# A change to a kernel

A Trainium2 kernel in raw Bass. Each change is traced through the code before it is run; then its result is given, and at the end why.

## The inputs

From the reference program:

~~~python
D_MODEL = 2048
BATCH = 1
SEQ = 256
DEPTH = 1
CHUNK = 64
N_MEM = 256
POOL_WINDOWS = (2, 4, 8, 16)
POOL_GROUPS = len(POOL_WINDOWS)
POOL_WIDTH = D_MODEL
POOL_GROUP_DIM = POOL_WIDTH // POOL_GROUPS
SSD_EXPAND = 2
SSD_INNER = SSD_EXPAND * D_MODEL
SSD_HEAD_DIM = 64
SSD_HEADS = SSD_INNER // SSD_HEAD_DIM
SSD_GROUPS = 8
SSD_STATE = 128
SSD_CONV = 4
SSD_CONV_DIM = SSD_INNER + 2 * SSD_GROUPS * SSD_STATE
N_BRANCH = 2
IN_COLS = POOL_WIDTH + SSD_INNER + SSD_CONV_DIM + SSD_HEADS + N_BRANCH * D_MODEL
X_HEADS = 4
X_HEAD_DIM = 128
X_WIDTH = X_HEADS * X_HEAD_DIM
D_FF = 5632
EPS = 1e-6
kernel_name = "hybrid_pool_ssd_macaron_sandwich_block"
~~~

The reference program's inputs, by name, type and shape:

~~~text
x: float32 [1, 256, 2048]
mem: float32 [1, 256, 2048]
ffn1_pre_g: float32 [1, 2048]
ffn1_w1: float32 [1, 2048, 5632]
ffn1_w3: float32 [1, 2048, 5632]
ffn1_w2: float32 [1, 5632, 2048]
ffn1_post_g: float32 [1, 2048]
mix_pre_g: float32 [1, 2048]
w_in: float32 [1, 2048, 16448]
b_gate: float32 [1, 4096]
pool_w: float32 [1, 4, 512, 512]
pool_scale: float32 [1, 2048]
w_pool_out: float32 [1, 2048, 2048]
conv_w: float32 [1, 4, 6144]
conv_b: float32 [1, 6144]
dt_bias: float32 [1, 64]
a_log: float32 [1, 64]
d_skip: float32 [1, 64]
ssd_norm_g: float32 [1, 4096]
w_ssd_out: float32 [1, 4096, 2048]
w_mix_out: float32 [1, 2048, 2048]
mix_post_g: float32 [1, 2048]
xattn_pre_g: float32 [1, 2048]
mem_norm_g: float32 [1, 2048]
w_q: float32 [1, 2048, 512]
w_k: float32 [1, 2048, 512]
w_v: float32 [1, 2048, 512]
w_xo: float32 [1, 512, 2048]
xattn_post_g: float32 [1, 2048]
ffn2_pre_g: float32 [1, 2048]
ffn2_w1: float32 [1, 2048, 5632]
ffn2_w3: float32 [1, 2048, 5632]
ffn2_w2: float32 [1, 5632, 2048]
ffn2_post_g: float32 [1, 2048]
~~~

## The kernel

This version passes the check below. Parts that the changes do not touch are left out, as marked.

~~~python
from contextlib import ExitStack
import concourse.bass as bass
from concourse import mybir
ALU = mybir.AluOpType
ACT = mybir.ActivationFunctionType
F32 = mybir.dt.float32
F32R = mybir.dt.float32r
BF16 = mybir.dt.bfloat16
AX = mybir.AxisListType
P = 128
RING = 4
AHEAD = 3
CK = 2
NCOL = 512
EPS = 1e-6
# ... lines 16 to 18 left out
X_HEADS = 4
KB = 1024
BASE = 16512
def hybrid_block(nc, x, mem, ffn1_pre_g, ffn1_w1, ffn1_w3, ffn1_w2, ffn1_post_g, mix_pre_g, w_in, b_gate,
# ... lines 23 to 26 left out
    _, S, D = x.shape
    DFF = ffn1_w1.shape[2]
    INNER = w_ssd_out.shape[1]
    CONV = conv_w.shape[2]
    HEADS = dt_bias.shape[1]
    GROUPS = (CONV - INNER) // 2 // P
    HPG = HEADS // GROUPS
    T = S // P
    KD = D // P
    M = NCOL // P
    NJ = D // NCOL
    NP = DFF // NCOL
    CD = KD // CK
# ... lines 40 to 83 left out
    def first(name):
        return jobs[name][1]
    def end(name):
        return jobs[name][1] + jobs[name][2]
    def slot(name):
        return jobs[name][0] % 2
# ... lines 90 to 94 left out
    areas = {0: [], 1: []}
    for q in range(4):
        areas[q % 2].append(("pre0", q))
# ... lines 98 to 103 stand in the diff
    areas[0] += [("merged", j) for j in range(NJ)] + [("mem", q) for q in range(4)]
    for q in range(4):
        areas[q % 2].append(("pre2", q))
# ... lines 107 to 111 left out
    def use(k, name):
        return areas[k].index(name) + 1
# ... lines 114 to 117 left out
    with ExitStack() as ctx:
        def at(name, kb, shape, dt=F32):
            return nc.alloc_sbuf_tensor_at(name, shape, dt, offset=BASE + int(kb * KB))
# ... lines 121 to 123 left out
        res = at("res", 48, [P, T, D])
        uh = at("uh", 64, [P, KD, S], F32R)
        ul = at("ul", 80, [P, KD, S], F32R)
        hidh = at("hidh", 96, [P, DFF // P, S], F32R)
        hidl = at("hidl", 140, [P, DFF // P, S], F32R)
        silu_g = at("silu_g", 184, [P, T, NCOL])
        hid = at("hid", 188, [P, T, NCOL])
        F = at("F", 184, [P, T, D])
# ... lines 132 to 135 left out
        pool_x = at("pool_x", 148, [P, M, S])
        win_a = at("win_a", 152, [P, M, S])
        win_b = at("win_b", 156, [P, M, S])
# ... lines 139 to 144 stand in the diff
        cT = at("cT", 144, [P, M, S])
        E = at("E", 140, [P, HPG, 3 * P])
        csb = at("csb", 152, [P, HPG, T, P])
        xc = at("xc", 160, [P, M, S])
        X = at("X", 164, [P, T, NCOL])
# ... lines 150 to 158 stand in the diff
        dtb_bc = at("dtb_bc", 172, [P, HEADS])
        alog_bc = at("alog_bc", 172.25, [P, HEADS])
        dt_rows = at("dt_rows", 172.5, [HEADS, S])
        ynh = at("ynh", 128, [P, INNER // P, S], F32R)
        ynl = at("ynl", 96, [P, INNER // P, S], F32R)
        sig_b = at("sig_b", 160, [P, T, D])
# ... lines 165 to 169 left out
        V = at("V", 148, [P, T, NCOL])
        qT = at("qT", 152, [P, M, S])
        prob = at("prob", 156, [P, T, X_HEADS, S])
# ... lines 173 to 175 left out
        smax = at("smax", 180, [P, 4, T * X_HEADS])
        row_bc = at("row_bc", 200, [P, 2, NCOL])
        d_bc = at("d_bc", 204, [P, HEADS])
        ident = at("ident", 204.5, [P, P])
        tri = at("tri", 205, [P, P])
# ... lines 181 to 193 stand in the diff
        A = ctx.enter_context(nc.psum_tensor("A", [P, 2, T, NCOL], F32))
        def tok(s):
            return J[:, s]
        def feat(s):
            return J[:, s].rearrange("p t (a n) -> p (t a) n", n=S)
        def area(k):
            return A[:, k].rearrange("p t (a n) -> p (t a) n", n=S)
        cs_dram = nc.dram_tensor("cs_dram", [T, HEADS, P], F32).ap()
        def sem(name):
            return ctx.enter_context(nc.semaphore(name))
# ... lines 204 to 208 left out
        evacuated = [sem("evacuated0"), sem("evacuated1")]
        row_loaded = [sem("row_loaded0"), sem("row_loaded1")]
        t_ready = [sem("t_ready0"), sem("t_ready1")]
        t_high = [sem("t_high0"), sem("t_high1")]
        t_moved = [sem("t_moved0"), sem("t_moved1")]
# ... lines 214 to 220 left out
        res_ready = sem("res_ready")
        res_squares = sem("res_squares")
        var_ready = sem("var_ready")
        root_ready = sem("root_ready")
        normed = sem("normed")
        step = sem("step")
        mix_loaded = sem("mix_loaded")
        pooled_ready = sem("pooled_ready")
# ... lines 229 to 231 left out
        gate_biased = sem("gate_biased")
        gate_ready = sem("gate_ready")
        dt_step = sem("dt_step")
        dt_func = sem("dt_func")
# ... lines 236 to 253 left out
        max_ready = sem("max_ready")
# ... lines 255 to 401 left out
        def _(pe):
# ... lines 403 to 413 left out
            def token_chunks(name, xh, xl, ks, last_k, i=None, per=0, before=None):
                o = tok(slot(name))
                for k in ks:
# ... lines 417 to 419 left out
                    for kk in range(CK):
                        for t in range(T):
# ... lines 422 to 424 left out
                            mm = nc.tensor.matmul(o[:, t], a, wl[:, r, kk], start=False,
                                                  stop=(k == last_k and kk == CK - 1))
                    mm.then_inc(used, 1)
            def feature_chunks(name, xh, xl, ks, last_k, i=None, per=0, before=None):
                o = feat(slot(name))
                for k in ks:
                    if before is not None:
                        before(k)
                    r = take(i, per)
                    for kk in range(CK):
                        a, b = xh[:, k * CK + kk], xl[:, k * CK + kk]
                        for m in range(M):
                            h, l = wh[:, r, kk, m * P:(m + 1) * P], wl[:, r, kk, m * P:(m + 1) * P]
                            nc.tensor.matmul(o[:, m], h, b, start=(k == 0 and kk == 0 and m % 2 == 0), stop=False,
                                             skip_group_check=True)
                            nc.tensor.matmul(o[:, m], h, a, start=False, stop=False, skip_group_check=True)
                            mm = nc.tensor.matmul(o[:, m], l, a, start=False,
                                                  stop=(k == last_k and kk == CK - 1), skip_group_check=True)
                    mm.then_inc(used, 1)
            def claim_area(k, name, i=None, per=1):
                n = use(k, name) - 1
                if n >= 1:
                    pe.wait_ge(t_moved[k], lin(n, i, per))
            def turn(k, src):
                o = area(k)
                for m in range(M):
# ... lines 451 to 467 stand in the diff
                        pe.wait_ge(x_loaded[q], 16)
                    else:
                        pe.wait_ge(res_ready, updates_before(n) + T * (q + 1))
                    claim_area(q % 2, (f"pre{n}", q))
                    turn(q % 2, res[:, :, q * NCOL:(q + 1) * NCOL])
            def pre_wait(n):
                def before(k):
                    if k % 2 == 0:
                        q = k // 2
                        pe.wait_ge(t_moved[q % 2], use(q % 2, (f"pre{n}", q)))
                return before
# ... lines 479 to 484 left out
            def ffn(f):
# ... lines 486 to 489 left out
                def pair(i=None):
# ... lines 491 to 495 left out
                    before = pre_wait(n) if i is None else None
# ... lines 497 to 513 left out
                with pe.Fori(0, NJ // 2) as i:
                    chunk[0] = first(("down", f, 0))
                    for o in range(2):
                        claim(("down", f, o), i)
                        token_chunks(("down", f, o), hidh, hidl, range(CF - 2), CF - 1, i, 2 * CF)
                        pe.wait_ge(t_moved[0], use(0, ("hidden", f, NP - 1)))
# ... lines 520 to 524 left out
            nc.tensor.transpose(J[:, 0, 0, 0:KD], rows[0:KD, 0, :], ident[0:KD, 0:KD]).then_inc(cols_ready, 1)
            turn_res(0, (1,))
# ... lines 527 to 536 stand in the diff
            wdh = wh[:, r].rearrange("p k n -> p (k n)").rearrange("p (k n) -> p k n", n=HEADS)
            wdl = wl[:, r].rearrange("p k n -> p (k n)").rearrange("p (k n) -> p k n", n=HEADS)
            for k in range(KD):
                nc.tensor.matmul(o, wdh[:, k], ul[:, k], start=(k == 0), stop=False)
                nc.tensor.matmul(o, wdh[:, k], uh[:, k], start=False, stop=False)
                mm = nc.tensor.matmul(o, wdl[:, k], uh[:, k], start=False, stop=(k == KD - 1))
            mm.then_inc(used, 1)
# ... lines 544 to 548 left out
            pe.wait_ge(evacuated[slot("dt")], moved("dt"))
# ... lines 550 to 577 left out
            def cb(half, pair):
                pe.wait_ge(bc_silu, 2 * half + 2)
                claim_area(1, ("cb", 2 * half + pair))
                for q in range(2):
                    m = 2 * pair + q
                    nc.tensor.matmul(A[:, 1, q, 0:S], bT[:, m, 0:P], cT[:, m, :], start=True, stop=True)
                    mm = nc.tensor.matmul(A[:, 1, q, S:S + P], bT[:, m, P:S], cT[:, m, P:S], start=True, stop=True)
# ... lines 585 to 596 left out
            def group(i=None):
# ... lines 598 to 621 left out
                for h in range(HPG):
# ... lines 623 to 625 left out
                    mm = nc.tensor.matmul(A[:, 1, 1, c], E[:, h, 2 * P:3 * P], Xdt[:, 1, c], start=False, stop=True)
# ... lines 627 to 648 left out
            for j in range(NJ):
                claim(("mix_out", j))
                if j == 0:
                    pe.wait_ge(t_moved[0], use(0, ("merged", NJ - 2)))
                for k in range(CD):
                    if j == 0 and k == 3:
                        turn_merged(NJ - 1)
                    if j == 0 and k == CD - 2:
                        pe.wait_ge(t_moved[0], use(0, ("merged", NJ - 1)))
                    if (j, k) in ((1, 3), (1, 6), (2, 1), (2, 4)):
                        q = ((1, 3), (1, 6), (2, 1), (2, 4)).index((j, k))
                        pe.wait_ge(mem_normed, T)
                        claim_area(0, ("mem", q))
                        turn(0, memx[:, :, q * NCOL:(q + 1) * NCOL])
                    token_chunks(("mix_out", j), uh, ul, range(k, k + 1), CD - 1)
# ... lines 664 to 674 stand in the diff
            pe.wait_ge(evacuated[slot("k")], moved("k"))
            pe.wait_ge(evacuated[slot("q")], moved("q"))
            for t in range(T):
                claim_area(t, f"score{t}")
                for h in range(X_HEADS):
                    mm = nc.tensor.matmul(area(t)[:, h], qT[:, h, t * P:(t + 1) * P], kT[:, h], start=True, stop=True)
                mm.then_inc(t_ready[t], 1)
            token_chunks("v", memh, meml, range(1, 7), CD - 1)
            pe.wait_ge(probs_scaled, T)
            for mt in range(T):
# ... lines 685 to 688 left out
                tr.then_inc(t_ready[mt], 1)
# ... lines 690 to 694 left out
            for h in range(X_HEADS):
                if h == X_HEADS // 2:
                    pe.wait_ge(evacuated[slot("v")], moved("v"))
                for mt in range(T):
                    mm = nc.tensor.matmul(feat(slot("attend"))[:, h], V[:, mt, h * P:(h + 1) * P], probT[:, mt, h],
# ... lines 700 to 712 left out
        def _(act):
            at_chunk = [0]
            act.dma_start(rows[0:KD, 0, :], ffn1_pre_g[0].rearrange("(b p) -> b p", p=P)).then_inc(first_row_loaded, 16)
            def advance(i=None, per=0):
                c = at_chunk[0] + AHEAD
                at_chunk[0] += 1
                if c < NCH:
                    r = c % RING
                    act.wait_ge(loaded[r], lin(16 * (c // RING + 1), i, 16 * per // RING))
                    if i is not None or c >= RING:
                        act.wait_ge(used, lin(c - RING + 1, i, per))
                    nc.scalar.activation(wh[:, r], raw[:, r], ACT.Copy).then_inc(high, 1)
            def to(n, i=None, per=0):
                assert at_chunk[0] <= n, (at_chunk[0], n)
                while at_chunk[0] < n:
                    advance(i, per)
            def done(i=None, per=0):
                act.wait_ge(used, lin(at_chunk[0], i, per))
# ... lines 731 to 733 left out
            roots = [0]
# ... lines 735 to 739 left out
            def next_root(ap=slice(0, T)):
                roots[0] += 1
                root(roots[0], None, ap)
# ... lines 743 to 747 left out
            def split_area(k, name, gain, dst):
                act.wait_ge(t_ready[k], use(k, name))
# ... lines 750 to 753 left out
            def pre_high(n, q):
                split_area(q % 2, (f"pre{n}", q), G_COL[f"pre{n}"] + q * M, uh[:, q * M:(q + 1) * M])
            def res_square(n, t):
                if n == 0:
                    for q in range(4):
                        act.wait_ge(x_loaded[q], 16)
# ... lines 760 to 776 stand in the diff
                first_splits(1)
                pre_high(n, 1)
                first_splits(2)
                advance()
                pre_high(n, 2)
                advance()
                pre_high(n, 3)
                advance()
                for t in range(T):
                    res_square(n, t)
                next_root()
            def ffn(f):
                def silu(i=None):
                    done(i, 2 * CD)
# ... lines 791 to 799 stand in the diff
                    dst = hidh[:, j * M:(j + 1) * M] if i is None else hidh[:, bass.ds(i * M, M)]
                    nc.scalar.activation(dst, area(0), ACT.Copy).then_inc(t_high[0], 1)
                c0 = first(("gate", f, 0))
# ... lines 803 to 818 left out
                if f == 0:
                    with act.Fori(0, NJ // 2) as i:
                        at_chunk[0] = d0
                        for o in range(2):
                            to(d0 + (o + 1) * CF, i, 2 * CF)
                            done(i, 2 * CF)
                            before = names[number(("down", f, o)) - 1]
                            act.wait_ge(evacuated[slot(before)], i + moved(before))
                            for t in range(T):
                                sq = nc.scalar.activation(A[:, 1, t], tok(slot(("down", f, o)))[:, t], ACT.Square,
                                                          accum_out=ssq_job[:, t, bass.ds(i * 2 + o, 1)])
# ... lines 830 to 837 left out
            fetch_root(0)
            act.wait_ge(cols_ready, 2)
# ... lines 840 to 864 stand in the diff
                    act.wait_ge(used, end(f"pw{g - 1}"))
                nc.scalar.activation(poolh[:], win_a[:], ACT.Copy).then_inc(pooled_high, 1)
            def pool_mixed(g):
                to(end(f"pw{g}"))
                done()
                for m in range(M):
                    c = PS_COL + g * M + m
                    a = nc.scalar.activation(mixh[:, g * M + m], feat(slot(f"pw{g}"))[:, m], ACT.Copy, scale=cols[:, c:c + 1])
# ... lines 873 to 887 stand in the diff
            def conv_silu(name, dst, n, i=None, per=0):
                act.wait_ge(evacuated[slot(name)], lin(moved(name), i, 1))
                nc.scalar.activation(dst, dst, ACT.Silu).then_inc(n, 1)
            pool_mixed(3)
            c0 = first(("gate_a", 0))
            with act.Fori(0, NJ) as j:
                at_chunk[0] = c0
                to(c0 + CD + 1, j, 2 * CD)
                act.wait_ge(gate_biased, j + 1)
                nc.scalar.activation(sig_a[:], sig_a[:], ACT.Sigmoid).then_inc(gate_ready, 1)
# ... lines 898 to 905 left out
            def finish_square(g0, i=None):
                act.wait_ge(gated, lin(g0 + 1, i, 1))
                for t in range(T):
                    sq = nc.scalar.activation(zs[:, t], yb[:, t], ACT.Square, accum_out=ssq_res[:, t:t + 1])
                sq.then_inc(y_squares, 1)
            def finish_z(g0, i=None):
# ... lines 912 to 918 stand in the diff
                    if i is None:
                        dst, sc = yn[:, g0 * M + m], cols[:, NG_COL + g0 * M + m:NG_COL + g0 * M + m + 1]
# ... lines 921 to 924 left out
                a.then_inc(t_moved[0], 1)
# ... lines 926 to 987 left out
            for t in range(T):
                if t >= 1:
                    act.wait_ge(mem_squares, t)
                nc.scalar.activation(mem_junk[:], memx[:, t], ACT.Square, accum_out=ssq_res[:, t:t + 1]).then_inc(mem_squares, 1)
# ... lines 992 to 999 left out
                    to(first(("mix_out", jj)) + k)
                    split_area(0, ("mem", q), G_COL["mem"] + q * M, memh[:, q * M:(q + 1) * M])
# ... lines 1002 to 1013 stand in the diff
            to(end("k"))
            done()
            nc.scalar.activation(kT[:], feat(slot("k")), ACT.Copy).then_inc(evacuated[slot("k")], 1)
            to(end("k") + 2)
            pre_high(2, 2)
            pre_high(2, 3)
            to(end("q"))
# ... lines 1021 to 1032 stand in the diff
            to(first("v") + 7)
            for mt in range(T):
                act.wait_ge(t_ready[mt], use(mt, f"probT{mt}"))
                nc.scalar.activation(probT[:, mt], area(mt), ACT.Copy).then_inc(t_moved[mt], 1)
            to(end("v"))
            done()
            nc.scalar.activation(V[:, :, 0:2 * P], tok(slot("v"))[:, :, 0:2 * P], ACT.Copy).then_inc(v_moved, 1)
            nc.scalar.activation(V[:, :, 2 * P:], tok(slot("v"))[:, :, 2 * P:], ACT.Copy).then_inc(evacuated[slot("v")], 1)
            for b in range(2):
                act.wait_ge(attended, b + 1)
                nc.scalar.activation(oh[:, 2 * b:2 * b + 2], feat(slot("attend"))[:, 2 * b:2 * b + 2], ACT.Copy).then_inc(o_high, 1)
# ... lines 1044 to 1055 left out
        def _(dve):
            at_chunk = [0]
            steps = [0]
            loop = [None, 0]
            def link(ins):
                steps[0] += 1
                ins.then_inc(step, 1)
                dve.wait_ge(step, lin(steps[0], *loop))
            def advance(i=None, per=0):
                c = at_chunk[0] + AHEAD
                at_chunk[0] += 1
                if c < NCH:
                    r = c % RING
                    dve.wait_ge(high, lin(c + 1, i, per))
                    nc.vector.tensor_tensor(wl[:, r], raw[:, r], wh[:, r].bitcast(F32), ALU.subtract).then_inc(low, 1)
            def to(n, i=None, per=0):
                assert at_chunk[0] <= n, (at_chunk[0], n)
                while at_chunk[0] < n:
                    advance(i, per)
            def done(i=None, per=0):
                dve.wait_ge(used, lin(at_chunk[0], i, per))
# ... lines 1077 to 1079 left out
            roots = [0]
            def inv_root(total, n_elem, ap=slice(0, T)):
                roots[0] += 1
                nc.vector.tensor_scalar(sv[:, ap], total, 1.0 / n_elem, EPS, ALU.mult, ALU.add).then_inc(var_ready, 1)
                dve.wait_ge(root_ready, roots[0])
                link(nc.vector.reciprocal(sr[:, ap], ss[:, ap]))
# ... lines 1086 to 1092 left out
            def gain_product(name, i, col):
                row_wait(name, i)
                nc.vector.tensor_tensor(F[:, :, col], tok(slot(name)),
                                        row_bc[:, slot(name)].unsqueeze(1).to_broadcast([P, T, NCOL]),
                                        ALU.mult).then_inc(evacuated[slot(name)], 1)
            def post_var(factor):
                link(nc.vector.tensor_reduce(ssum, ssq_job, AX.X, ALU.add))
                f = factor ** -2
                nc.vector.tensor_scalar(sv, ssum, f / D, f * EPS, ALU.mult, ALU.add).then_inc(var_ready, 1)
            def update(n, t, c):
                nc.vector.scalar_tensor_tensor(out=res[:, t, c], in0=F[:, t, c], scalar=sr[:, t:t + 1], in1=res[:, t, c],
                                               op0=ALU.mult, op1=ALU.add).then_inc(res_ready, 1)
            def post_norm(n, last_name, pause=lambda: None, between=lambda q: None):
                if n != 3:
                    dve.wait_ge(evacuated[slot(last_name)], moved(last_name))
                roots[0] += 1
                dve.wait_ge(root_ready, roots[0])
                link(nc.vector.reciprocal(sr, ss))
# ... lines 1111 to 1128 stand in the diff
                        dve.wait_ge(t_high[k], high_use(k, name) - 1 + m // 2)
                    l = nc.vector.scalar_tensor_tensor(out=dst[:, m], in0=area(k)[:, m], scalar=cols[:, gain + m:gain + m + 1],
                                                       in1=hi[:, m].bitcast(F32), op0=ALU.mult, op1=ALU.subtract)
# ... lines 1132 to 1148 stand in the diff
                        first_splits(q)
                        pre_low(n, q)
                    first_splits(2)
                advance()
                pre_low(n, 2)
                advance()
                pre_low(n, 3)
                if n == 0:
# ... lines 1157 to 1167 stand in the diff
                def hidden_low(i=None, j=0):
                    dve.wait_ge(t_high[0], lin(high_use(0, ("hidden", f, j)), i, 1))
                    sl = slice(j * M, (j + 1) * M) if i is None else bass.ds(i * M, M)
                    nc.vector.tensor_tensor(hidl[:, sl], area(0), hidh[:, sl].bitcast(F32), ALU.subtract).then_inc(t_moved[0], 1)
                def pair(i=None):
# ... lines 1173 to 1175 left out
                    if i is not None:
                        hidden_low(i - 1)
                    to(c0 + 2 * CD, i, 2 * CD)
# ... lines 1179 to 1185 stand in the diff
                with dve.Fori(1, NP) as j:
                    pair(j)
                at_chunk[0] = first(("down", f, 0))
# ... lines 1189 to 1197 left out
                else:
                    for j in range(NJ):
                        to(end(("down", f, j)))
                        gained(("down", f, j), 3 * NJ + j + 1, col=slice(j * NCOL, (j + 1) * NCOL),
                               last=0.5 if j == NJ - 1 else None)
            dve.wait_ge(cols_ready, 1)
# ... lines 1204 to 1214 stand in the diff
                dve.wait_ge(step, steps[0])
                src = pool_x
                for n in range(g + 1):
# ... lines 1218 to 1225 left out
                nc.vector.tensor_tensor(win_a[:], win_b[:], pool_x[:], ALU.subtract).then_inc(pooled_ready, 1)
# ... lines 1227 to 1229 left out
            def pool_mixed(g):
                to(end(f"pw{g}"))
                dve.wait_ge(pw_high, g + 1)
                for m in range(M):
                    c = PS_COL + g * M + m
                    l = nc.vector.scalar_tensor_tensor(out=mixl[:, g * M + m], in0=feat(slot(f"pw{g}"))[:, m],
                                                       scalar=cols[:, c:c + 1], in1=mixh[:, g * M + m].bitcast(F32),
                                                       op0=ALU.mult, op1=ALU.subtract)
                l.then_inc(evacuated[slot(f"pw{g}")], 1)
            def conv(name, dst, blk, i=None, per=0, blk_per=0, pause=True):
# ... lines 1240 to 1245 stand in the diff
                for m in range(M):
                    l = nc.vector.tensor_scalar(dst[:, m], o[:, m], col(TAPS - 1, m), col(None, m), ALU.mult, ALU.add)
                link(l)
                for sh in range(1, TAPS):
# ... lines 1250 to 1252 left out
                    if sh < TAPS - 1:
                        link(l)
                    else:
# ... lines 1256 to 1271 stand in the diff
            dve.wait_ge(dt_func, 3)
            nc.vector.tensor_scalar(ab, ex, 1.0, None, ALU.add).then_inc(dt_step, 1)
            dve.wait_ge(dt_step, 1)
            dve.wait_ge(dt_func, 4)
# ... lines 1276 to 1283 left out
            nc.vector.scalar_tensor_tensor(out=av, in0=dtv, scalar=-1.0, in1=small[:, EA].unsqueeze(1).to_broadcast([P, T, HEADS]),
                                           op0=ALU.mult, op1=ALU.mult).then_inc(a_ready, 1)
# ... lines 1286 to 1311 left out
            with dve.Fori(0, NJ) as j:
                at_chunk[0] = c0
                loop[0] = j
                loop[1] = 0
# ... lines 1316 to 1324 stand in the diff
                done(j, 2 * CD)
                dve.wait_ge(gate_ready, j + 1)
                nc.vector.tensor_tensor(F[:, :, bass.ds(j * NCOL, NCOL)], tok(slot(("pool_out", 0))), sig_a[:],
                                        ALU.mult).then_inc(merged, 1)
                dve.wait_ge(merged, j + 1)
                dve.sem_inc(evacuated[slot(("pool_out", 0))], 1)
# ... lines 1331 to 1334 left out
            def cb_masked(half, pair):
                dve.wait_ge(t_ready[1], use(1, ("cb", 2 * half + pair)))
# ... lines 1337 to 1351 left out
            def finish_gate(g0, i=None):
                dve.wait_ge(t_ready[1], lin(use(1, ("Y", g0)), i, 1))
                nc.vector.tensor_tensor(yb[:], A[:, 1], yb[:], ALU.add).then_inc(t_moved[1], 1)
                dve.wait_ge(t_moved[1], lin(use(1, ("Y", g0)), i, 1))
                dve.wait_ge(evacuated[slot(("z", 0))], lin(moved(("z", g0)), i, 1))
                nc.vector.tensor_tensor(yb[:], yb[:], zs[:], ALU.mult).then_inc(gated, 1)
            def finish_var(g0, i=None):
                dve.wait_ge(y_squares, lin(g0 + 1, i, 1))
                nc.vector.tensor_scalar(sv, ssq_res, 1.0 / WG, EPS, ALU.mult, ALU.add).then_inc(var_ready, 1)
            def finish_scale(g0, i=None):
                dve.wait_ge(root_ready, lin(g_root + g0 + 1, i, 1))
                link(nc.vector.reciprocal(sr, ss))
                for t in range(T):
# ... lines 1365 to 1377 stand in the diff
                    dve.wait_ge(t_moved[1], use(1, ("cb", 1)))
                    conv("C1", cT, INNER // P + GROUPS + M)
                else:
# ... lines 1381 to 1406 left out
                nc.vector.tensor_tensor(E[:], E[:], c.to_broadcast([P, HPG, 3 * P]), ALU.mult).then_inc(w_ready, 1)
                to(c0 + CD + 6, i, per)
                dve.wait_ge(t_moved[0], lin(use(0, ("xT", 0)), i, 2))
                dt_sl = slice(0, HPG) if i is None else bass.ds(i * HPG, HPG)
                nc.vector.tensor_tensor(heads(Xdt[:]), heads(X[:]), small[:, DTV:DTV + T, dt_sl].unsqueeze(3).to_broadcast([P, T, HPG, HEAD_DIM]),
                                        ALU.mult).then_inc(xdt_ready, 1)
                link(nc.vector.tensor_tensor(heads(yb[:]), heads(X[:]),
# ... lines 1414 to 1424 stand in the diff
            at_chunk[0] = c0
            to(c0 + 1)
            finish_gate(GROUPS - 1)
# ... lines 1428 to 1434 left out
                                        ynh[:, b * M:(b + 1) * M].bitcast(F32), ALU.subtract).then_inc(yn_low, 1)
            for j in range(NJ):
                name = ("gate_b", j)
# ... lines 1438 to 1445 stand in the diff
                    for b in range(3 * j, min(3 * j + 3, GROUPS)):
                        to(end(name) + 2 + b - 3 * j)
                        yn_split(b)
            def merged_low(j):
                dve.wait_ge(t_high[0], high_use(0, ("merged", j)))
                nc.vector.tensor_tensor(ul[:, j * M:(j + 1) * M], area(0), uh[:, j * M:(j + 1) * M].bitcast(F32),
                                        ALU.subtract).then_inc(t_moved[0], 1)
            for j in range(NJ):
# ... lines 1454 to 1462 left out
                nc.vector.tensor_tensor(sg, tok(slot(name)), sg, ALU.mult).then_inc(evacuated[slot(name)], 1)
                dve.wait_ge(evacuated[slot(name)], moved(name))
                nc.vector.tensor_tensor(Fj, Fj, sg, ALU.add).then_inc(merged, 1)
# ... lines 1466 to 1470 left out
            for t in range(T):
                nc.vector.tensor_scalar(memx[:, t], memx[:, t], sr[:, t:t + 1], None, ALU.mult).then_inc(mem_normed, 1)
            for j in range(NJ):
                to(end(("mix_out", j)))
                gained(("mix_out", j), NJ + j + 1, col=slice(j * NCOL, (j + 1) * NCOL), last=1.0 if j == NJ - 1 else None)
                for jj, k, q in {0: ((1, 3, 0), (1, 6, 1)), 1: ((2, 1, 2), (2, 4, 3))}.get(j, ()):
# ... lines 1477 to 1483 stand in the diff
            to(end("k") + 2)
# ... lines 1485 to 1496 stand in the diff
                n = slice(t * X_HEADS, (t + 1) * X_HEADS)
                dve.wait_ge(probs, t + 1)
                dve.sem_inc(t_moved[t], 1)
                link(nc.vector.reciprocal(smax[:, 3, n], smax[:, 2, n]))
                nc.vector.tensor_tensor(prob[:, t], prob[:, t], smax[:, 3, n].unsqueeze(2).to_broadcast([P, X_HEADS, S]),
                                        ALU.mult).then_inc(probs_scaled, 1)
            to(end("v"))
            for b in range(2):
# ... lines 1505 to 1507 left out
                o.then_inc((o_low, evacuated[slot("attend")])[b], 1)
# ... lines 1509 to 1546 left out
~~~

## The check

Each version is built for the chip and then run in the instruction-level simulator with its race detector on. The run must end, and the outputs must be finite and agree with the reference within bounds. A version can fail by a data race, a semaphore race, a deadlock, NaN or inf, wrong values, a read of memory that it has not written, or a refusal by the build. The simulator fills memory that was never written with NaN and refuses most reads of bytes that still belong to an earlier tile. The race detector takes semaphore waits and drains, with what follows from them, as order. Queue order serves between TensorE's matmuls and transposes, except in the row-tile case below; on another engine it does not order a compute instruction's write after an earlier compute instruction's read, whatever the distance. It also counts as data races, when nothing orders them, two engines on one PSUM bank and 32-partition quadrant, reads included; two matmuls from different row tiles of one tiling mode into one bank and quadrant; and two Pool instructions in which different Q7 cores both read or both write the same 16 partitions, the cores being counted from each operand's start partition. A wait on an engine's compute instruction covers its earlier compute instructions. Most reads of SBUF or PSUM bytes last written under another tensor's name are refused, padding included.

## Change 1, to the kernel above

~~~diff
--- before.py
+++ after.py
@@ -98,6 +98,7 @@
     areas[0] += [("hidden", 0, j) for j in range(NP)]
     for q in range(4):
         areas[q % 2].append(("pre1", q))
+    areas[0] += ["rbc"]
     areas[1] += ["dt", "cs", "csT", ("cb", 0), ("cb", 1), ("cb", 2), ("cb", 3)] + [("Y", g) for g in range(GROUPS)]
     for g in range(GROUPS):
         areas[0] += [("xT", g), ("yT", g)]
@@ -139,6 +140,7 @@
         sig_a = at("sig_a", 160, [P, T, NCOL])
         invc = at("invc", 164, [P, 4, S])
         diag = at("diag", 156, [P, T, P])
+        ones = at("ones", 157, [P, P])
         yn = at("yn", 96, [P, INNER // P, S])
         cbm = at("cbm", 128, [P, GROUPS, 3 * P])
         bT = at("bT", 140, [P, M, S])
@@ -150,9 +152,11 @@
         Xdt = at("Xdt", 168, [P, T, NCOL])
         zs = at("zs", 172, [P, T, NCOL])
         yb = at("yb", 176, [P, T, NCOL])
-        small = at("small", 180, [P, 16, HEADS])
-        DTR, AB, EX, LG, DTV, AV, CS, REM = 0, 2, 4, 6, 8, 10, 12, 14
-        EA = 15
+        rbc = at("rbc", 180, [P, S])
+        small = at("small", 181, [P, 8, HEADS])
+        DTV, AV, CS, REM, EA = 0, 2, 4, 6, 7
+        dtw = at("dtw", 184, [P, 8, HEADS])
+        DTR, AB, EX, LG = 0, 2, 4, 6
         cst = at("cst", 168, [P, P])
         upper = at("upper", 169, [P, P])
         rows = at("rows", 168, [P, 4, P])
@@ -181,13 +185,12 @@
         cols = at("cols", 205.5, [P, 368])
         stat = at("stat", 206.9375, [P, 32])
         ssq_job = stat[:, 0:8].rearrange("p (t j) -> p t j", t=T)
-        ssum, sv, ss, sr, ssq_res, sr_ffn = (stat[:, 8 + 2 * i:10 + 2 * i] for i in range(6))
-        ssq_half = stat[:, 20:24].rearrange("p (t h) -> p t h", t=T)
-        UPDATES = {1: 2 * T, 2: 2 * T, 3: NJ * T, 4: 2 * T}
+        ssum, sv, ss, sr, ssq_res, sr_u, sr_q = (stat[:, 8 + 2 * i:10 + 2 * i] for i in range(7))
+        UPDATES = {1: NJ * T, 2: NJ * T, 3: NJ * T, 4: 2 * T}
         def updates_before(n):
             return sum(UPDATES[b] for b in UPDATES if b < n)
         def squares_before(n):
-            return (0, T, 3 * T, 5 * T)[n]
+            return n * T
         G_COL = {"pre0": 0, "pre1": KD, "pre2": 2 * KD, "pre3": 3 * KD, "mem": 4 * KD}
         PS_COL, NG_COL, CW_COL, CB_COL = 5 * KD, 6 * KD, 8 * KD, 8 * KD + 192
         J = ctx.enter_context(nc.psum_tensor("J", [P, 2, T, NCOL], F32))
@@ -451,17 +454,6 @@
                     for t in range(T):
                         tr = nc.tensor.transpose(o[:, m, t * P:(t + 1) * P], src[:, t, m * P:(m + 1) * P], ident[:])
                 tr.then_inc(t_ready[k], 1)
-            def turn_pre(n, qs):
-                for q in qs:
-                    claim_area(q % 2, (f"pre{n}", q))
-                    for t in range(T):
-                        pe.wait_ge(normed, 1 + T * (n - 1) + t + 1)
-                        for m in range(M):
-                            c = slice(q * NCOL + m * P, q * NCOL + (m + 1) * P)
-                            mm = nc.tensor.matmul(area(q % 2)[:, m, t * P:(t + 1) * P], res[:, t, c], diag[:, t],
-                                                  start=True, stop=True, skip_group_check=True)
-                        if t == T - 1:
-                            mm.then_inc(t_ready[q % 2], 1)
             def turn_res(n, qs):
                 for q in qs:
                     if n == 0:
@@ -527,10 +519,14 @@
             pe.wait_ge(cols_ready, 2)
             ffn(0)
             claim("pin0")
-            turn_pre(1, (0, 1))
+            turn_res(1, (0, 1))
             feature_chunks("pin0", uh, ul, range(0, 2), CD - 1, before=pre_wait(1))
-            turn_pre(1, (2, 3))
-            feature_chunks("pin0", uh, ul, range(2, CD), CD - 1, before=pre_wait(1))
+            turn_res(1, (2, 3))
+            feature_chunks("pin0", uh, ul, range(2, 7), CD - 1, before=pre_wait(1))
+            pe.wait_ge(normed, 2)
+            claim_area(0, "rbc")
+            nc.tensor.matmul(A[:, 0, 0, 0:S], ones[:], diag[:].rearrange("p t n -> p (t n)"), start=True, stop=True).then_inc(t_ready[0], 1)
+            feature_chunks("pin0", uh, ul, range(7, CD), CD - 1, before=pre_wait(1))
             claim("dt")
             r = take()
             o = J[0:HEADS, slot("dt"), 0, 0:S]
@@ -664,11 +660,11 @@
             pe.wait_ge(t_moved[0], use(0, ("mem", 3)))
             claim("k")
             feature_chunks("k", memh, meml, range(0, 7), CD - 1)
-            turn_pre(2, (0, 1))
+            turn_res(2, (0, 1))
             feature_chunks("k", memh, meml, range(7, CD), CD - 1)
             claim("q")
             feature_chunks("q", uh, ul, range(0, 2), CD - 1, before=pre_wait(2))
-            turn_pre(2, (2, 3))
+            turn_res(2, (2, 3))
             feature_chunks("q", uh, ul, range(2, CD), CD - 1, before=pre_wait(2))
             claim("v")
             token_chunks("v", memh, meml, range(0, 1), CD - 1)
@@ -760,17 +756,6 @@
                 else:
                     act.wait_ge(res_ready, updates_before(n + 1))
                 nc.scalar.activation(F[:, t], res[:, t], ACT.Square, accum_out=ssq_res[:, t:t + 1]).then_inc(res_squares, 1)
-            def half_square(n, t, h):
-                act.wait_ge(res_ready, updates_before(n) + 2 * t + h + 1)
-                c = slice(h * D // 2, (h + 1) * D // 2)
-                nc.scalar.activation(F[:, t, c], res[:, t, c], ACT.Square, accum_out=ssq_half[:, t, h:h + 1]).then_inc(res_squares, 1)
-            def pre_norm(n):
-                for t in range(T):
-                    for h in range(2):
-                        half_square(n, t, h)
-                    next_root(slice(t, t + 1))
-                for q in range(4):
-                    pre_high(n, q)
             def pre_norm_behind(n, first_splits=lambda r: None):
                 first_splits(0)
                 pre_high(n, 0)
@@ -791,9 +776,9 @@
                     if i is not None:
                         act.wait_ge(evacuated[slot(("up", f, 0))], lin(moved(("up", f, 0)), i - 1, 1))
                     if i is None:
-                        act.wait_ge(normed, {0: 1, 1: 2 * T + 2}[f])
+                        act.wait_ge(normed, {0: 1, 1: 4}[f])
                     for t in range(T):
-                        a = nc.scalar.activation(silu_g[:, t], tok(slot(("gate", f, 0)))[:, t], ACT.Silu, scale=sr_ffn[:, t:t + 1])
+                        a = nc.scalar.activation(silu_g[:, t], tok(slot(("gate", f, 0)))[:, t], ACT.Silu, scale=sr_u[:, t:t + 1])
                     a.then_inc(evacuated[slot(("gate", f, 0))], 1)
                 def hidden_high(i=None, j=0):
                     act.wait_ge(t_ready[0], lin(use(0, ("hidden", f, j)), i, 1))
@@ -840,25 +825,17 @@
             pre_norm_behind(0, first_split)
             ffn(0)
             next_root()
-            pre_norm(1)
-            to(end("pin0"))
-            done()
-            nc.scalar.activation(pool_x[:], feat(slot("pin0")), ACT.Copy).then_inc(evacuated[slot("pin0")], 1)
+            pre_norm_behind(1)
             to(end("dt") + 2)
             act.wait_ge(mix_loaded, 64)
             nc.scalar.activation(small[:, EA], alog_bc[:], ACT.Exp).then_inc(dt_func, 1)
             act.wait_ge(t_moved[1], use(1, "dt"))
-            nc.scalar.activation(small[:, EX:EX + T], small[:, DTR:DTR + T], ACT.Abs).then_inc(dt_func, 1)
+            nc.scalar.activation(dtw[:, EX:EX + T], dtw[:, DTR:DTR + T], ACT.Abs).then_inc(dt_func, 1)
             act.wait_ge(dt_func, 2)
-            nc.scalar.activation(small[:, EX:EX + T], small[:, EX:EX + T], ACT.Exp, scale=-1.0).then_inc(dt_func, 1)
+            nc.scalar.activation(dtw[:, EX:EX + T], dtw[:, EX:EX + T], ACT.Exp, scale=-1.0).then_inc(dt_func, 1)
             to(end("dt") + 3)
             act.wait_ge(dt_step, 1)
-            nc.scalar.activation(small[:, LG:LG + T], small[:, AB:AB + T], ACT.Ln).then_inc(dt_func, 1)
-            def pool_in(g):
-                to(end(f"pin{g}"))
-                done()
-                act.wait_ge(pooled_ready, g)
-                nc.scalar.activation(pool_x[:], feat(slot(f"pin{g}")), ACT.Copy).then_inc(evacuated[slot(f"pin{g}")], 1)
+            nc.scalar.activation(dtw[:, LG:LG + T], dtw[:, AB:AB + T], ACT.Ln).then_inc(dt_func, 1)
             def pool_high(g):
                 act.wait_ge(pooled_ready, g + 1)
                 if g >= 1:
@@ -873,15 +850,12 @@
                 a.then_inc(pw_high, 1)
             to(end("dt") + 3)
             pool_high(0)
-            pool_in(1)
             pool_mixed(0)
             to(end("pw0") + 3)
             pool_high(1)
-            pool_in(2)
             pool_mixed(1)
             to(end("pw1") + 3)
             pool_high(2)
-            pool_in(3)
             pool_mixed(2)
             to(end("pw2") + 3)
             pool_high(3)
@@ -912,7 +886,9 @@
                 act.wait_ge(used, lin(end(("z", g0)), i, 2 * CD))
                 if i is not None or g0 >= 1:
                     act.wait_ge(root_ready, lin(g_root + g0, i, 1))
-                nc.scalar.activation(zs[:], tok(slot(("z", 0))), ACT.Silu).then_inc(evacuated[slot(("z", 0))], 1)
+                for t in range(T):
+                    a = nc.scalar.activation(zs[:, t], tok(slot(("z", 0)))[:, t], ACT.Silu, scale=sr_u[:, t:t + 1])
+                a.then_inc(evacuated[slot(("z", 0))], 1)
             def finish_y(g0, i=None):
                 act.wait_ge(t_ready[0], lin(use(0, ("yT", g0)), i, 2))
                 for m in range(M):
@@ -1002,12 +978,9 @@
             next_root()
             advance()
             for t in range(T):
-                for h in range(2):
-                    advance()
-                    half_square(2, t, h)
-            for t in range(T):
-                next_root(slice(t, t + 1))
                 advance()
+                res_square(2, t)
+            next_root()
             to(first("k") + 7)
             pre_high(2, 0)
             pre_high(2, 1)
@@ -1021,12 +994,11 @@
             done()
             nc.scalar.activation(qT[:], feat(slot("q")), ACT.Copy).then_inc(evacuated[slot("q")], 1)
             to(first("v") + 2)
-            scale = float(P) ** -0.5
             for t in range(T):
                 act.wait_ge(max_ready, t + 1)
                 for h in range(X_HEADS):
                     n = t * X_HEADS + h
-                    e = nc.scalar.activation(prob[:, t, h], area(t)[:, h], ACT.Exp, bias=smax[:, 1, n:n + 1], scale=scale,
+                    e = nc.scalar.activation(prob[:, t, h], area(t)[:, h], ACT.Exp, bias=smax[:, 1, n:n + 1], scale=sr_q[:, t:t + 1],
                                              accum_out=smax[:, 2, n:n + 1])
                 e.then_inc(probs, 1)
                 advance()
@@ -1111,18 +1083,18 @@
                 pause()
                 if UPDATES[n] == NJ * T:
                     for q in range(NJ):
-                        if q == NJ - 1:
+                        if n == 3 and q == NJ - 1:
                             gain_product(last_name, None, slice(q * NCOL, (q + 1) * NCOL))
                             dve.wait_ge(evacuated[slot(last_name)], moved(last_name))
                         for t in range(T):
                             update(n, t, slice(q * NCOL, (q + 1) * NCOL))
+                        pause()
                         if q >= NJ - 2:
                             between(q - (NJ - 2))
                 else:
                     for t in range(T):
                         for q in range(2):
                             update(n, t, slice(q * D // 2, (q + 1) * D // 2))
-                            pause()
             def low_area(k, name, gain, hi, dst):
                 for m in range(M):
                     if m % 2 == 0:
@@ -1132,17 +1104,11 @@
                 l.then_inc(t_moved[k], 1)
             def pre_low(n, q):
                 low_area(q % 2, (f"pre{n}", q), G_COL[f"pre{n}"] + q * M, uh[:, q * M:(q + 1) * M], ul[:, q * M:(q + 1) * M])
-            def pre_scale(n, pause=lambda: None):
-                for t in range(T):
-                    dve.wait_ge(res_squares, squares_before(n) + 2 * (t + 1))
-                    link(nc.vector.tensor_tensor(ssq_res[:, t:t + 1], ssq_half[:, t, 0:1], ssq_half[:, t, 1:2], ALU.add))
-                    inv_root(ssq_res[:, t:t + 1], D, ap=slice(t, t + 1))
-                    nc.vector.tensor_scalar(diag[:, t], ident[:], sr[:, t:t + 1], None, ALU.mult).then_inc(normed, 1)
-                    pause()
-            def pre_norm(n):
-                pre_scale(n)
-                for q in range(4):
-                    pre_low(n, q)
+            def pre_root(n):
+                dve.wait_ge(res_squares, squares_before(n) + T)
+                roots[0] += 1
+                nc.vector.tensor_scalar(sv, ssq_res, 1.0 / D, EPS, ALU.mult, ALU.add).then_inc(var_ready, 1)
+                dve.wait_ge(root_ready, roots[0])
             def pre_norm_behind(n, first_splits=lambda r: None):
                 if n == 0:
                     for q in range(2):
@@ -1157,11 +1123,14 @@
                     dve.wait_ge(cols_ready, 3)
                     nc.vector.tensor_copy(cols[:, KD:], J[:, 1, 0, KD:368]).then_inc(cols_ready, 1)
                 advance()
-                dve.wait_ge(res_squares, squares_before(n) + T)
-                roots[0] += 1
-                nc.vector.tensor_scalar(sv, ssq_res, 1.0 / D, EPS, ALU.mult, ALU.add).then_inc(var_ready, 1)
-                dve.wait_ge(root_ready, roots[0])
-                nc.vector.reciprocal(sr_ffn, ss).then_inc(normed, 1)
+                pre_root(n)
+                if n != 1:
+                    nc.vector.reciprocal(sr_u, ss).then_inc(normed, 1)
+                else:
+                    link(nc.vector.reciprocal(sr_u, ss))
+                    for t in range(T):
+                        d = nc.vector.tensor_scalar(diag[:, t], ident[:], sr_u[:, t:t + 1], None, ALU.mult)
+                    d.then_inc(normed, 1)
             def ffn(f):
                 c0 = first(("gate", f, 0))
                 g, u = ("gate", f, 0), ("up", f, 0)
@@ -1179,7 +1148,7 @@
                     done(i, 2 * CD)
                     dve.wait_ge(evacuated[slot(g)], lin(moved(g), i, 1))
                     for t in range(T):
-                        h = nc.vector.scalar_tensor_tensor(out=hid[:, t], in0=tok(slot(u))[:, t], scalar=sr_ffn[:, t:t + 1],
+                        h = nc.vector.scalar_tensor_tensor(out=hid[:, t], in0=tok(slot(u))[:, t], scalar=sr_u[:, t:t + 1],
                                                            in1=silu_g[:, t], op0=ALU.mult, op1=ALU.mult)
                     h.then_inc(evacuated[slot(u)], 1)
                 pair()
@@ -1204,11 +1173,15 @@
             nc.vector.tensor_copy(cols[:, 0:KD], J[:, 0, 0, 0:KD]).then_inc(cols_ready, 1)
             pre_norm_behind(0, first_split)
             ffn(0)
+            nc.vector.memset(ones[:], 1.0)
             dve.wait_ge(job_squares, NJ)
             post_var(0.5)
-            post_norm(1, ("down", 0, NJ - 1))
-            pre_norm(1)
+            post_norm(1, ("down", 0, NJ - 1), between=lambda q: pre_low(1, q))
+            pre_norm_behind(1)
             def pool_window(g):
+                done()
+                nc.vector.tensor_tensor(pool_x[:], feat(slot(f"pin{g}")), rbc[:].unsqueeze(1).to_broadcast([P, M, S]),
+                                        ALU.mult).then_inc(evacuated[slot(f"pin{g}")], 1)
                 dve.wait_ge(evacuated[slot(f"pin{g}")], moved(f"pin{g}"))
                 if g >= 1:
                     dve.wait_ge(pooled_high, g)
@@ -1240,6 +1213,7 @@
                 done(i, per)
                 nb = CONV // P
                 o = feat(slot(name))
+                link(nc.vector.tensor_tensor(o, o, rbc[:].unsqueeze(1).to_broadcast([P, M, S]), ALU.mult))
                 def col(tap, m):
                     c = CW_COL + tap * nb + blk + m if tap is not None else CB_COL + blk + m
                     return cols[:, c:c + 1] if i is None else cols[:, bass.ds(i * blk_per + c, 1)]
@@ -1256,16 +1230,20 @@
                         l.then_inc(evacuated[slot(name)], 1)
                     if pause:
                         advance(i, per)
+            dve.wait_ge(t_ready[0], use(0, "rbc"))
+            nc.vector.tensor_copy(rbc[:], A[:, 0, 0, 0:S]).then_inc(t_moved[0], 1)
             to(end("pin0"))
+            dve.wait_ge(t_moved[0], use(0, "rbc"))
             dve.wait_ge(mix_loaded, 64)
             pool_window(0)
             to(end("dt"))
             done()
-            nc.vector.tensor_copy(dt_rows[:], J[0:HEADS, slot("dt"), 0, 0:S]).then_inc(evacuated[slot("dt")], 1)
+            nc.vector.tensor_tensor(dt_rows[:], J[0:HEADS, slot("dt"), 0, 0:S], rbc[0:HEADS], ALU.mult).then_inc(evacuated[slot("dt")], 1)
             to(end("dt") + 2)
             dve.wait_ge(mix_loaded, 64)
             dve.wait_ge(t_ready[1], use(1, "dt"))
-            dtr, ab, ex, lg, dtv, av = (small[:, n:n + T] for n in (DTR, AB, EX, LG, DTV, AV))
+            dtr, ab, ex, lg = (dtw[:, n:n + T] for n in (DTR, AB, EX, LG))
+            dtv, av = (small[:, n:n + T] for n in (DTV, AV))
             nc.vector.tensor_tensor(dtr, A[:, 1, 0, 0:T * HEADS].rearrange("p (t h) -> p t h", t=T),
                                     dtb_bc[:].unsqueeze(1).to_broadcast([P, T, HEADS]), ALU.add).then_inc(t_moved[1], 1)
             to(end("dt") + 3)
@@ -1316,9 +1294,10 @@
                 to(c0 + CD, j, 2 * CD)
                 done(j, 2 * CD)
                 row_wait(("gate_a", 0), j)
-                nc.vector.tensor_tensor(sig_a[:], tok(slot(("gate_a", 0))),
-                                        row_bc[:, slot(("gate_a", 0))].unsqueeze(1).to_broadcast([P, T, NCOL]),
-                                        ALU.add).then_inc(gate_biased, 1)
+                for t in range(T):
+                    b = nc.vector.scalar_tensor_tensor(out=sig_a[:, t], in0=tok(slot(("gate_a", 0)))[:, t], scalar=sr_u[:, t:t + 1],
+                                                       in1=row_bc[:, slot(("gate_a", 0))], op0=ALU.mult, op1=ALU.add)
+                b.then_inc(gate_biased, 1)
                 dve.wait_ge(gate_biased, j + 1)
                 dve.sem_inc(evacuated[slot(("gate_a", 0))], 1)
                 to(c0 + 2 * CD, j, 2 * CD)
@@ -1365,13 +1344,14 @@
                     l = nc.vector.tensor_scalar(yb[:, t], yb[:, t], sr[:, t:t + 1], None, ALU.mult)
                 l.then_inc(y_normed, 1)
             g_root = roots[0]
-            GROUP_STEPS = 5
+            GROUP_STEPS = 6
+            FIRST_STEPS = 3
             step0 = steps[0]
             def group(i=None):
                 c0 = first(("x", 0))
                 at_chunk[0] = c0
                 per = 2 * CD
-                steps[0] = step0 if i is None else step0 + 2
+                steps[0] = step0 if i is None else step0 + FIRST_STEPS
                 loop[0], loop[1] = i, GROUP_STEPS
                 if i is None:
                     dve.wait_ge(used, c0)
@@ -1414,11 +1394,11 @@
                                              d_bc[:, dt_sl].unsqueeze(1).unsqueeze(3).to_broadcast([P, T, HPG, HEAD_DIM]), ALU.mult))
                 to(c0 + 2 * CD, i, per)
             group()
-            assert steps[0] == step0 + GROUP_STEPS + 2, steps[0] - step0
+            assert steps[0] == step0 + GROUP_STEPS + FIRST_STEPS, steps[0] - step0
             with dve.Fori(1, GROUPS) as g:
                 group(g)
-            assert steps[0] == step0 + 2 + GROUP_STEPS
-            steps[0] = step0 + 2 + GROUP_STEPS * GROUPS
+            assert steps[0] == step0 + FIRST_STEPS + GROUP_STEPS
+            steps[0] = step0 + FIRST_STEPS + GROUP_STEPS * GROUPS
             loop[0] = None
             roots[0] = g_root + GROUPS
             c0 = first(("gate_b", 0))
@@ -1438,8 +1418,10 @@
                 to(end(name))
                 done()
                 row_wait(name)
-                nc.vector.tensor_tensor(sig_b[:, :, j * NCOL:(j + 1) * NCOL], tok(slot(name)),
-                                        row_bc[:, slot(name)].unsqueeze(1).to_broadcast([P, T, NCOL]), ALU.add).then_inc(gate_biased, 1)
+                for t in range(T):
+                    b = nc.vector.scalar_tensor_tensor(out=sig_b[:, t, j * NCOL:(j + 1) * NCOL], in0=tok(slot(name))[:, t],
+                                                       scalar=sr_u[:, t:t + 1], in1=row_bc[:, slot(name)], op0=ALU.mult, op1=ALU.add)
+                b.then_inc(gate_biased, 1)
                 dve.wait_ge(gate_biased, NJ + j + 1)
                 dve.sem_inc(evacuated[slot(name)], 1)
                 if j < NJ - 1:
@@ -1477,7 +1459,9 @@
                     to(first(("mix_out", jj)) + k)
                     low_area(0, ("mem", q), G_COL["mem"] + q * M, memh[:, q * M:(q + 1) * M], meml[:, q * M:(q + 1) * M])
             post_norm(2, ("mix_out", NJ - 1), pause=advance)
-            pre_scale(2, advance)
+            pre_root(2)
+            link(nc.vector.reciprocal(sr_u, ss))
+            nc.vector.tensor_scalar(sr_q, sr_u, float(P) ** -0.5, None, ALU.mult).then_inc(normed, 1)
             to(first("k") + 7)
             pre_low(2, 0)
             pre_low(2, 1)
@@ -1485,12 +1469,12 @@
             pre_low(2, 2)
             pre_low(2, 3)
             to(first("v") + 1)
-            scale = float(P) ** -0.5
+            dve.wait_ge(normed, 3)
             for t in range(T):
                 n = slice(t * X_HEADS, (t + 1) * X_HEADS)
                 dve.wait_ge(t_ready[t], use(t, f"score{t}"))
                 link(nc.vector.tensor_reduce(smax[:, 0, n], area(t), AX.X, ALU.max))
-                nc.vector.tensor_scalar(smax[:, 1, n], smax[:, 0, n], -scale, None, ALU.mult).then_inc(max_ready, 1)
+                nc.vector.tensor_scalar(smax[:, 1, n], smax[:, 0, n], sr_q[:, t:t + 1], -1.0, ALU.mult, ALU.mult).then_inc(max_ready, 1)
             for t in range(T):
                 advance()
                 advance()
~~~

### Trace

1. Hunks in order.
- `areas[0]` gains "rbc" after ("pre1", 2).
- New SBUF names: `ones` at 157, `rbc` at 180, `small` moved to 181 with 8 rows, `dtw` at 184; indices DTV, AV, CS, REM, EA = 0, 2, 4, 6, 7.
- `stat` gains `sr_u`, `sr_q`; `UPDATES` 1 and 2 become NJ*T; `squares_before` becomes n*T.
- PE: `turn_pre` replaced by `turn_res`; a `ones` by `diag` matmul into `A[:, 0, 0, 0:S]`.
- ACT: `half_square`, `pre_norm`, `pool_in` and the pin0 copy removed; `normed` constant 4; `sr_u` and `sr_q` as scales; dt work in `dtw`.
- DVE: `post_norm` goes by column blocks; `pre_root`; `diag` from `sr_u`; memset of `ones`; `rbc` copy; scaling in `pool_window`, `conv`, `dt_rows`, both gates; step constants; `sr_q`.

2. Sizes. T = 256/128 = 2, KD = 16, M = 4, NJ = 4, CD = 8, NP = 11, HEADS = 64.
- `diag` [P, 2, 128] fp32 covers 156 to 157 KB; `ones` covers 157 to 157.5.
- `rbc` is 1 KB, 180 to 181. `small` is 8*64*4 = 2 KB, 181 to 183. `dtw` is 2 KB, 184 to 186, on top of `F`, `silu_g`.
- `stat` slices end at 8+2*6+2 = 22, inside 32 columns.
- `hidl` is 44*256*4 = 44 KB, 140 to 184 KB. `ones`, `rbc` and `small` all lie inside it.

3. Where in `hidl` does `ones` fall? 157 − 140 = 17, so it is the first half of every partition's row `hidl[:, 17]`. With CK = 2 that row belongs to chunk k = 8 of each down job: `token_chunks(("down", f, o), hidh, hidl, range(CF - 2), ...)` takes those tensors as its operands on each of the four down jobs, and CF = 44/2 = 22.

4. When does the memset run? The DVE order is `ffn(0)`, then `nc.vector.memset(ones[:], 1.0)`, then `dve.wait_ge(job_squares, NJ)`. The memset stands before that wait, so the question is whether the end of DVE `ffn(0)` already covers PE's last read of row 17.
- The f == 0 branch of the DVE down section (lines 1189 to 1197) is left out.
- The printed `advance` gives a bound that any such branch carries. At `at_chunk` = n−1 it handles c = n+2 and waits `high >= c+1`. ACT produces that after `act.wait_ge(used, c - RING + 1)` = n−1.
- On reaching `end(("down", 0, 3))` DVE therefore knows `used >= end − 1`: PE has finished chunks 0 to 20 of the last down job, chunk 8 among them. A wait on a compute instruction covers its engine's earlier compute instructions.
- `post_norm` with n = 1 waits `evacuated[slot(last_name)]` and does not call `gain_product`, so the last job's gain product sits before it, and that product needs the finished job.
The memset follows the last read of row 17; `diag` is written later still. The read of `ones` by PE is behind `normed >= 2`, a later DVE instruction, which covers the memset.

5. `normed` counts. pre0 gives 1; pre1 gives 2 on the last `diag` write; `sr_q` gives 3; pre3 gives 4. PE waits 2, DVE waits 3, ACT waits 1 and 4. All match, each from DVE in order.

6. `res_ready`. With column-block updates, `updates_before(n) + T*(q+1)` is 2, 4, 6, 8 for n = 1 and 10 to 16 for n = 2, which are the ends of blocks q. `res_square(1, t)` waits `updates_before(2)` = 8 + ... which needs care: the sum over b < 2 is `UPDATES[1]` = 8, exactly all updates of block 1, and `turn_res(1)` uses `updates_before(1)` = 0. `res_square(2, t)` waits `updates_before(3)` = 16. The passing code already called `res_square(3)` with `updates_before(4)` = 24 under the new sums, all of block 3. The Square's write to `F[:, t]` is thus after the updates' reads of `F`. `res_squares` waits are 2, 4, 6, 8.

7. Deadlock around pin0? Let c0 = first("pin0"). PE needs splits for chunks c0 to c0+6 before `normed >= 2`. At `at_chunk` = c0 the splits through c0+2 exist.
- ACT `pre_norm_behind(1)` shows three `advance()` calls, giving c0+3, c0+4, c0+5, then squares and `next_root()`.
- DVE shows `advance()` three times before `pre_root(n)` in the printed lines: before `pre_low(n, 2)`, before `pre_low(n, 3)`, and after the `n == 0` block. That gives `wl` for c0+3, c0+4, c0+5.
- DVE then reaches `pre_root(1)`, gets the root from ACT and raises `normed` to 2 without PE chunk 6. ACT goes on with `to(end("dt") + 2)` and makes the high part of c0+6.
- DVE's next line is `dve.wait_ge(t_ready[0], use(0, "rbc"))`, which stands before `to(end("pin0"))`.
- PE raises that `t_ready[0]` only after `feature_chunks("pin0", uh, ul, range(2, 7), ...)`, that is after chunk k = 6.
Does chunk 6 have its `wl`? That depends on the DVE `at_chunk` value.

8. DVE `at_chunk` by hand. After the down jobs it equals c0. In `post_norm(1, ..., between=lambda q: pre_low(1, q))` the `pause` is the default no-op; `post_var` has no advance. `pre_norm_behind(1)` skips the `n == 0` block. The advance count stays three, so `at_chunk` = c0+3 and the last c handled is (c0+2)+AHEAD = c0+5. All lines of that function are printed between the context and the hunks: 1132 to 1148 and 1157 to 1167 stand in the diff and contain one `advance()`, already counted. The definitions that follow (`pool_window`, `pool_mixed`, `conv`) emit nothing until called. `low` therefore stands at c0+6 increments, chunks 0 to c0+5. Whether the left-out lines 1189 to 1197 or 1227 to 1229 run ahead is not shown; the else branch's `to(end(...))`, for f == 1, suggests that the f == 0 branch likewise ends at c0.

9. The cycle. Chunk k = 6 uses `wl[:, r, kk, ...]` after `take`, whose body is left out; `wl` for c0+6 is written only by DVE's `advance`, signalled on `low`. PE needs c0+6's low part, DVE writes it in `to(end("pin0"))`, that call is behind the wait for "rbc", and the "rbc" matmul is behind chunk 6 in PE's queue. Neither moves. Compare the k job, where PE also runs `range(0, 7)` first: there DVE calls `to(first("k") + 7)` before `pre_low(2, 0)` waits on PE, which supplies the splits. No such call precedes the "rbc" wait.

10. Remaining places. `conv` gains one `link`: 5 → 6 per group, and the extra C1 call 2 → 3, consistent with the asserts. REM = 6 and EA = 7 overlap if REM spans T rows; its uses are left out. `dtw` over `F` is written after the Square via the root chain. The in-place PSUM multiply has one PSUM input and a 4-byte output, both legal. `sr_u` is rewritten for n = 2 after mix_out is finished, past its z and gate readers. `pool_window` lost `pooled_ready >= g` before the `pool_x` write; these places come after pin0 in any case.

11. Weighing. Steps before pin0 close on their waits. The cycle of steps 7 to 9 holds on every schedule if DVE stands at c0+3, as the printed lines give, and it comes before any later overlap. The forecast is a deadlock at chunk 6 of pin0, with PE waiting for the low split and DVE waiting for `t_ready[0]` of "rbc".

Verdict before the run: it deadlocks (chance of passing: 12 in 100).

### Result

The version deadlocked.

~~~text
DeadlockException: Deadlock detected!
simulate(): machine quiescent with 46 timeline(s) still parked — deadlock:
  core 0 I-10851: parked on SemWait { wait: SyncWait { sync_type: semaphore, id: 102, ant_name: Some("loaded2"), wait_mode: sem_ge_imm, wait_value: Some(1104), wait_reg: None }, receive_overhead_ns: 4 }
  core 0 I-13004: parked on SemWait { wait: SyncWait { sync_type: semaphore, id: 112, ant_name: Some("t_ready0"), wait_mode: sem_ge_imm, wait_value: Some(16), wait_reg: None }, receive_overhead_ns: 7 }
  core 0 I-1923: parked on SemWait { wait: SyncWait { sync_type: semaphore, id: 117, ant_name: Some("t_moved1"), wait_mode: sem_ge_imm, wait_value: Some(7), wait_reg: None }, receive_overhead_ns: 8 }
  core 0 I-3499: parked on SemWait { wait: SyncWait { sync_type: semaphore, id: 105, ant_name: Some("low"), wait_mode: sem_ge_imm, wait_value: Some(271), wait_reg: None }, receive_overhead_ns: 29 }
[cut]
~~~

## Trying a fix

Steps 7 to 9 found this cycle. The DVE wait `t_ready0` >= 16 is `use(0, "rbc")`; `low` >= 271 is PE's chunk 6 of pin0 (264 + 6). The repair can supply that split before the wait. Likely the same slip: the new `pause()` between column updates outruns ACT's `res_square(2, 0)`.

~~~diff
--- before.py
+++ after.py
@@ -1089,5 +1089,4 @@
                         for t in range(T):
                             update(n, t, slice(q * NCOL, (q + 1) * NCOL))
-                        pause()
                         if q >= NJ - 2:
                             between(q - (NJ - 2))
@@ -1231,4 +1230,5 @@
                     if pause:
                         advance(i, per)
+            to(first("pin0") + 7)
             dve.wait_ge(t_ready[0], use(0, "rbc"))
             nc.vector.tensor_copy(rbc[:], A[:, 0, 0, 0:S]).then_inc(t_moved[0], 1)
~~~

The added call makes low parts through chunk 9 of pin0; its strictest wait needs only six finished chunks, so PE reaches the rbc matmul. Without the inner pause, block 2 finishes its updates after one advance, which ACT supplies before its squares, and `to(first("k") + 7)` makes the rest. Left-out pool calls, the scratch placed over `F`, and the new scalings have not yet been run, so a hidden race or wrong value remains the main risk. Chance of passing: 73 in 100.

The patched version passed the check.

The run confirms that the stall is gone; the patched version was not run on a chip. It cures the fault. For chunk 270, `to(first("pin0") + 4)` would do; the +7 also puts the splits of 271 to 273 ahead of the "rbc" copy. The try's "chunk 9 of pin0" is chunk 273: pin0 has only eight chunks, 264 to 271, so 272 and 273 belong to later jobs. The first hunk gives up the change's splits between column updates, rests on ScalarE's unprinted starting count, and was not tested alone. No other place to mend shows in the printed lines.

## Why change 1 failed

The rule comes from the code: before VectorE waits on the result of a TensorE instruction, it has to issue every split that TensorE consumes ahead of that instruction. Before the change, no "rbc" wait stood ahead of `to(end("pin0"))`.

The column loop falls under the same rule between VectorE and ScalarE, though no run showed a fault there. In `post_norm(2, ..., pause=advance)` the failing version advances four times before the last `update`. ScalarE shows two `advance()` calls before `res_square(2, 0)` waits for that update.

A chip would hang too (not run): the Trainium skill, "Debugging Trainium Hangs", names unsatisfiable semaphore waits as a cause of hangs.

The trace in hindsight. Step 8 decided the case, and steps 7 and 9 closed the cycle. One detail of step 10 is false: the `pooled_ready` wait stood in ScalarE's removed `pool_in`, not in `pool_window`, which took over the `pool_x` write without it. Its "extra C1 call 2 → 3" is also misnamed: with four taps a `conv` call goes from three links to four, and 2 → 3 is the first group's surplus over `GROUP_STEPS`, now `FIRST_STEPS`. No step examined the new `pause()` in the column-block loop of `post_norm`, which the patched version removes.

Steps 4, 8 and 9 rested on left-out lines (the down branch for f == 0, `take`). The two waits in the message settle steps 8 and 9: nothing unseen ran ahead, and TensorE does wait on `low`.

Step 10's doubts, REM beside EA and the dropped `pooled_ready` wait, stand unchanged in the patched version, so neither fails the check. REM and EA already met before the change, as 14 and 15. How many rows REM takes is not printed. The new `pool_x` write is likely ordered by `done()` in `pool_window`: the finished chunks it waits for used splits that VectorE issued after the earlier reads.

To carry over. When a change adds a wait on a TensorE result in the middle of a streamed job, count how many chunks the waiting engine has already split and compare that with the last chunk TensorE consumes before it produces that result.
